# A change to a kernel

A Trainium2 kernel in Tile for eight cores. Each change is traced through the code before it is run; then its result is given, and at the end why.

## The inputs

From the reference program:

~~~python
D_MODEL = 2048
BATCH = 1
SEQ = 256
DEPTH = 1
D_CONV = 512
N_CONV_GROUPS = 4
D_ATT = 1024
N_HEADS = 8
HEAD_DIM = 128
D_CFM = 512
N_CFM_GROUPS = 4
D_MIX = D_CONV + D_ATT + D_CFM
D_IN = 3 * D_CONV + 3 * D_ATT + 2 * D_CFM
SHORT_CONV_W = 3
CFM_CONV_W = 31
MOBA_BLOCK = 256
MOBA_TOPK = 3
Q_CHUNK = 64
N_GROUPS = 4
EXPERTS_PER_GROUP = 8
N_EXPERTS = N_GROUPS * EXPERTS_PER_GROUP
TOPK_IN_GROUP = 2
D_EXPERT = 512
ROW_BLOCK = 128
EPS = 1e-6
NEG = -1e30
kernel_name = 'hymba_parallel_conv_moba_conformer_hmoe'
_drawn_inputs = setup_float32
def setup_float32(seed: int = 0) -> dict:
    key = jax.random.key(0)
    ks = jax.random.split(key, 20)
    L, D = DEPTH, D_MODEL
    def nrm(k, shape, scale):
        return jax.random.normal(k, shape, jnp.float32) * scale
    return {
        'x': nrm(ks[0], (BATCH, SEQ, D), 1.0),
        'norm1_g': 1.0 + nrm(ks[1], (L, D), 0.01),
        'w_in': nrm(ks[2], (L, D, D_IN), D ** -0.5),
        'conv_a_w': nrm(ks[3], (L, SHORT_CONV_W, D_CONV), SHORT_CONV_W ** -0.5),
        'conv_c_w': nrm(ks[4], (L, CFM_CONV_W, D_CFM), CFM_CONV_W ** -0.5),
        'conv_c_b': nrm(ks[5], (L, D_CFM), 0.01),
        'ln_c_g': 1.0 + nrm(ks[6], (L, D_CFM), 0.01),
        'ln_c_b': nrm(ks[7], (L, D_CFM), 0.01),
        'w_out': nrm(ks[8], (L, D_MIX, D), D_MIX ** -0.5),
        'norm2_g': 1.0 + nrm(ks[9], (L, D), 0.01),
        'router_g_w': nrm(ks[10], (L, D, N_GROUPS), D ** -0.5),
        'router_g_b': nrm(ks[11], (L, N_GROUPS), 0.01),
        'router_e_w': nrm(ks[12], (L, D, N_EXPERTS), D ** -0.5),
        'router_e_b': nrm(ks[13], (L, N_EXPERTS), 0.01),
        'w_gate': nrm(ks[14], (L, N_EXPERTS, D, D_EXPERT), D ** -0.5),
        'w_up': nrm(ks[15], (L, N_EXPERTS, D, D_EXPERT), D ** -0.5),
        'w_down': nrm(ks[16], (L, N_EXPERTS, D_EXPERT, D), D_EXPERT ** -0.5),
        'final_g': 1.0 + nrm(ks[17], (D,), 0.01),
    }
def setup_float32(seed=0):
    import zlib
    import numpy as np
    out = dict(_drawn_inputs(seed))
    spreads = {}
    factors = {'norm1_g': 2.909,
     'conv_c_b': 3.441,
     'ln_c_g': 14.004,
     'ln_c_b': 49.054,
     'norm2_g': 3.218,
     'router_g_b': 8.883,
     'router_e_b': 19.693,
     'final_g': 180.779}
    for name, (base, spread) in spreads.items():
        noise = np.random.default_rng([zlib.crc32(name.encode()), seed]).standard_normal(out[name].shape)
        drawn = base * np.exp(spread * noise) if base else spread * noise
        out[name] = __import__('jax').numpy.asarray(drawn.astype(out[name].dtype))
    for name, factor in factors.items():
        out[name] = (out[name] * factor).astype(out[name].dtype)
    return out
def setup_inputs():
    return {k: jnp.asarray(v).astype(jnp.bfloat16) for k, v in setup_float32(0).items()}
~~~

## The kernel

This version passes the check below. Parts that the changes do not touch are left out, as marked.

~~~python
import numpy as np
import concourse.bass as bass
from concourse import mybir
from concourse.libnrt import PhysicalAddress, get_dma_mask_from_physical, logical_to_physical_core_id
BF = mybir.dt.bfloat16
F16 = mybir.dt.float16
F32 = mybir.dt.float32
ALU = mybir.AluOpType
ACTF = mybir.ActivationFunctionType
AX = mybir.AxisListType
AXES = ("core_a", "core_b", "hbm")
EPS = 1e-6
C = 64
C0 = 64
NE = 4
NB = 3
def input_shard_spec():
    return {
        "conv_a_w": (None, None, AXES),
        "conv_c_w": (None, None, AXES),
        "conv_c_b": (None, AXES),
        "ln_c_g": (None, AXES),
        "ln_c_b": (None, AXES),
        "w_out": (None, None, AXES),
        "router_g_w": (None, AXES, None),
        "router_e_w": (None, AXES, None),
        "w_gate": (None, AXES, None, None),
        "w_up": (None, AXES, None, None),
        "w_down": (None, AXES, None, None),
    }
def _core_of_rank(arm, rank):
    phys = logical_to_physical_core_id(arm.logical - arm.logical % 8 + rank, arm.node_id_4)
    return PhysicalAddress.from_phys(phys), get_dma_mask_from_physical(arm.pa.phys, phys)
def _consts(nc):
    p = np.arange(128)
    grp = (p[:, None] // 4 == p[None, :] // 4).astype(np.float32) / 2048
    slope = np.zeros((8, 128, 2), np.float32)
    for r in range(8):
        slope[r, :, 0] = 2.0 ** (-(r + 1))
        slope[r, :, 1] = 32 * r
    return (
        nc.inline_tensor(grp.astype(np.float32), name="ktab_f"),
        nc.inline_tensor(slope.reshape(1024, 2), name="ktab_slope"),
    )
def kernel(tc, ins, outs):
    nc = tc.nc
    out = outs[0][0]
    tab_f, tab_slope = _consts(nc)
    sy, act, dve, pool_e, pe = nc.sync, nc.scalar, nc.vector, nc.gpsimd, nc.tensor
    stream = []
    def load(out_ap, in_ap, units=10):
        i = sy.dma_start(out=out_ap, in_=in_ap)
        size = 1
        for d in out_ap.shape:
            size *= d
        total = size = -(-size // 65536)
        for prev, psize in reversed(stream):
            total += psize
            if total > units:
                tc.add_manual_dep(
                    i.ins,
                    prev.ins.name,
                    mybir.DependencyInfo(mybir.DependencyClass.Sync, mybir.DependencyReason.DATA),
                    reason="stream depth",
                )
                break
        stream.append((i, size))
    with (
        tc.sbuf_pool(name="const", bufs=1) as cst,
        tc.sbuf_pool(name="wts", bufs=1) as wp,
    ):
        st_lg = cst.tile([128, 2, 37], F32, name="lg")
        xn_all = cst.tile([128, 2, 8, 256], BF, name="xn_all")
        identb = cst.tile([128, 128], BF, name="identb")
        tri = cst.tile([128, 128], BF, name="tri")
        sel = cst.tile([128, 16], BF, name="sel")
        iota_all = cst.tile([128, C], BF, name="iota_all")
        iota = cst.tile([128, C], BF, name="iota")
        identf = cst.tile([128, 128], F32, name="identf")
        grpf = cst.tile([128, 128], F32, name="grpf")
        own = cst.tile([128, 2, 32], BF, name="own")
        slope = cst.tile([128, 2], F32, name="slope")
        gT2 = cst.tile([128, 16], F32, name="gT2")
        rbias = cst.tile([128, 36], BF, name="rbias")
        gf = cst.tile([128, 512], BF, name="gf")
        onesb = cst.tile([128, 128], BF, name="onesb")
        onesf = cst.tile([128, 128], F32, name="onesf")
        x_sb = wp.tile([128, 2, 2048], BF, name="x_sb", tag="Xg0")
        xv = ins["x"][0].rearrange("(c p) d -> p c d", p=128)
        w12 = wp.tile([128, 16, 256], BF, name="w12", tag="Xg3")
        win = ins["w_in"][0].rearrange("(k p) c -> p k c", p=128)
        def load_x(q):
            load(x_sb[:, :, 512 * q : 512 * q + 512], xv[:, :, 512 * q : 512 * q + 512])
        def load_w12(q):
            load(w12[:, 4 * q : 4 * q + 4], win[:, 4 * q : 4 * q + 4, bass.ds(sec_sp, 256)])
        load_x(0)
        load_x(1)
        load_x(2)
        load_x(3)
        pid_sp = sy.partition_id()
        par_sp, duo_sp = pid_sp % 2, pid_sp // 2
        sec_sp = par_sp * 512 + duo_sp % 2 * 4096 + pid_sp // 4 * 256 + 512
        load_w12(0)
        load_w12(1)
        load_w12(2)
        load_w12(3)
        pid_dve = dve.partition_id()
        par_dve = pid_dve % 2
        par_pe = pe.partition_id() % 2
        pid_pool = pool_e.partition_id()
        epst = cst.tile([128, 1], F32, name="epst")
        act.preload_act_table_set("natural_log_exp_and_others")
        pool_e.memset(onesb[:], 1.0)
        pool_e.affine_select(out=identb[:], in_=onesb[:], pattern=[[-1, 128]], compare_op=ALU.is_equal, fill=0.0, base=0, channel_multiplier=1)
        pool_e.memset(epst[:], EPS)
        def rsqrt(dst, src, scale, part=slice(0, 128)):
            act.activation(dst, src, ACTF.Ln, bias=epst[part], scale=scale)
            act.activation(dst, dst, ACTF.Exp, scale=-0.5)
        pool_e.memset(onesf[:], 1.0)
        pool_e.tensor_copy(identf[:], identb[:])
        def load_expert(e, slot, depth=10, nk=2):
            gs = ins["w_gate"][0, e].rearrange("(p k) f -> p k f", p=128)
            us = ins["w_up"][0, e].rearrange("(p k) f -> p k f", p=128)
            ds_ = ins["w_down"][0, e].rearrange("(k p) f -> p k f", p=128)
            gt, dt_ = [], []
            for q in range(4):
                g = wp.tile([128, 2, 4, 512], BF, name="wgu", tag=f"{slot}g{q}")
                gt.append(g)
                for s in range(0, 4, nk):
                    k0 = 4 * q + s
                    load(g[:, 0, s : s + nk, :], gs[:, k0 : k0 + nk], depth)
                    load(g[:, 1, s : s + nk, :], us[:, k0 : k0 + nk], depth)
            for q in range(4):
                d = wp.tile([128, 4, 512], BF, name="wd", tag=f"{slot}d{q}")
                dt_.append(d)
                for s in range(0, 4, nk):
                    if e == 3 and q == 3:
                        load(d[:, :, 128 * s : 128 * s + 256], ds_[:, :, 512 * q + 128 * s : 512 * q + 128 * s + 256])
                    else:
                        load(d[:, s : s + nk], ds_[:, s : s + nk, 512 * q : 512 * q + 512], depth)
            return gt, dt_
        with tc.sbuf_pool(name="pa", bufs=1) as pa, tc.psum_pool(name="psd", bufs=1) as pd, tc.psum_pool(name="psa", bufs=7) as psp:
            def bank():
                return psp.tile([128, 512], F32, name="bk", tag="bk")
            def bankb():
                return psp.tile([128, 1024], BF, name="bkb", tag="bk")
            ln_src = pa.tile([1, 512], F32, name="ln_src")
            ln_dst = pa.tile([8, 512], F32, name="ln_dst")
            ac_src = pa.tile([128, 2, 256], BF, name="ac_src")
            ac_dst = pa.tile([128, 8, 2, 256], BF, name="ac_dst")
            yb_src = pa.tile([128, 256], F16, name="yb_src")
            yb_dst = pa.tile([128, 8, 256], F16, name="yb_dst")
            st_src = pa.tile([128, 2, 37], F32, name="st_src")
            st_dst = pa.tile([128, 8, 2, 37], F32, name="st_dst")
            xn_src = pa.tile([128, 2, 256], BF, name="xn_src")
            kvq = pa.tile([128, 3, 256], F32, name="kvq")
            t12 = pa.tile([128, 2, 256], F32, name="t12")
            cc_ctx = tc.collective(
                replica_groups=[list(range(8))],
                shared_outs=[ln_dst[:], ac_dst[:], yb_dst[:], st_dst[:], xn_all[:], kvq[:], t12[:]],
                sems=8,
            )
            cc = cc_ctx.__enter__()
            s_ln, s_ya, s_yb, s_st, s_xn, s_yc, s_pr, s_qd = cc.sems
            gv = pa.tile([16, 128], BF, name="gv")
            act.dma_start(out=gv[:], in_=ins["norm1_g"][0].rearrange("(k p) -> k p", p=128))
            wq = wp.tile([128, 8, 256], BF, name="wq", tag="Xd0")
            wx = [wp.tile([128, 8, 256], BF, name="wx_", tag=f"Xd{1 + h}") for h in range(2)]
            wb = wp.tile([128, 16, 64], BF, name="wb", tag="Xd3")
            for dst, off, wid in (
                (wb[:], 0, 64),
                (None, 2560, 256),
                (wq, 1536, 256),
# ... lines 174 to 185 left out
            cw = pa.tile([31, 128], BF, name="cw")
# ... lines 187 to 189 left out
            cvec = pa.tile([128, 3], BF, name="cvec")
# ... lines 191 to 193 left out
            rwa = pa.tile([128, 2, 4], BF, name="rwa")
            rwb = pa.tile([128, 2, 32], BF, name="rwb")
            pool_e.dma_start(out=rwa[:], in_=ins["router_g_w"][0].rearrange("(p m) e -> p m e", p=128))
            pool_e.dma_start(out=rwb[:], in_=ins["router_e_w"][0].rearrange("(p m) e -> p m e", p=128))
            rrow = pa.tile([1, 36], BF, name="rrow")
            pool_e.dma_start(out=rrow[:, 0:4], in_=ins["router_g_b"][0:1, :])
            pool_e.dma_start(out=rrow[:, 4:36], in_=ins["router_e_b"][0:1, :])
            g2l = pa.tile([128, 18], BF, name="g2l")
# ... lines 202 to 206 left out
            gT = pa.tile([128, 16], F32, name="gT")
            cwT = pa.tile([128, 31], F32, name="cwT")
            cvf = pa.tile([128, 5], F32, name="cvf")
            R = pa.tile([128, 256], F32, name="R")
            hi = wp.tile([128, 16, 256], BF, name="hi", tag="Xg1")
            lo = wp.tile([128, 16, 256], BF, name="lo", tag="Xg2")
            scr = wp.tile([128, 2048], BF, name="scr", tag="Bd3")
            scr2 = wp.tile([128, 2048], BF, name="scr2", tag="Bd2")
            bias = pa.tile([128, 2, 256], F32, name="bias")
            g2f = pa.tile([128, 2], F32, name="g2f")
            rwg = pa.tile([128, 2, 36], F32, name="rwg")
            xl = pa.tile([128, 2, 256], BF, name="xl")
            xl_flat = xl[:].rearrange("p a b -> p (a b)")
            wac = pa.tile([128, 8, 256], BF, name="wac")
            wyb = pa.tile([128, 8, 256], BF, name="wyb")
# ... lines 222 to 228 left out
            def fpa(name, w=256):
                return pa.tile([128, w], F32, name=name)
            ms = tc.manual_schedule(engines={mybir.EngineType.PE, mybir.EngineType.Activation, mybir.EngineType.DVE, mybir.EngineType.Pool})
            ms.__enter__()
            cbuf = wp.tile([128, 4, 256], F32, name="cbuf", tag="Bd1")
            zbuf = wp.tile([128, 1024], F32, name="zbuf", tag="Bd0")
            zp, dr = zbuf[:, 0:286], zbuf[:, 512:768]
            pT = pa.tile([128, 2, 256], F32, name="pT")
# ... lines 237 to 245 left out
            dps = pd.tile([128, 512], F32, name="dps")
            def warm(n):
                for _ in range(n):
                    pe.matmul(dps[:, 0:128], onesb[:], onesb[:], start=True, stop=True)
            def warm512(n):
                for _ in range(n):
                    pe.matmul(dps[:], onesb[:], xl_flat, start=True, stop=True)
# ... lines 253 to 258 left out
            def xpose(k):
                xt = bankb()
                for c in range(2):
                    pe.transpose(xt[:, c * 128 : c * 128 + 128], x_sb[:, c, 128 * k : 128 * k + 128], identb[:])
                act.activation(hi[:, k], xt[:, 0:256], ACTF.Copy, scale=gT[:, k : k + 1])
                dve.scalar_tensor_tensor(lo[:, k], xt[:, 0:256], gT[:, k : k + 1], hi[:, k], ALU.mult, ALU.subtract)
            def pstep(ps, w, k, mcols=128):
                pe.matmul(ps[0:mcols, 0:256], w[:, k], hi[:, k], start=(k == 0), stop=False)
                pe.matmul(ps[0:mcols, 0:256], w[:, k], lo[:, k], start=False, stop=(k == 15))
            p2 = bank()
            ss = pa.tile([128, 2, 4], F32, name="ss")
            rstd = pa.tile([128, 2], F32, name="rstd")
            rstdq = pa.tile([128, 2], F32, name="rstdq")
            def square(q):
                cols = slice(512 * q, 512 * q + 512)
                act.activation(scr[:, cols], x_sb[:, 0, cols], ACTF.Square, accum_out=ss[:, 0, q : q + 1])
                dve.scalar_tensor_tensor(scr2[:, cols], x_sb[:, 1, cols], 1.0, x_sb[:, 1, cols], ALU.mult, ALU.mult, accum_out=ss[:, 1, q : q + 1])
            LAG = 5
# ... lines 277 to 325 left out
            qbuf = wp.tile([128, 4, 256], F32, name="qbuf", tag="Bd3")
            pair_src, qT, vT = qbuf[:, 0:2], qbuf[:, 2], qbuf[:, 3]
            px = {}
            pq = {}
            def q_part(who, col, ks):
                for k in ks:
                    for i, t in enumerate((hi, lo)):
                        pe.matmul(pq[who][:, 0:256], wq[:, k, bass.ds(col, 128)], t[:, bass.ds(par_pe * 8 + k, 1)], start=(k + i == 0), stop=(k + i == 8))
# ... lines 334 to 342 left out
            v = pa.tile([128, 2, 128], F32, name="v")
            sc = [bank(), bank()]
            def value(c):
                pv = bank()
                pe.transpose(pv[:, 0:128], vT[:, 128 * c : 128 * c + 128], identf[:])
                return pv
# ... lines 349 to 351 left out
            sm = pa.tile([128, 2, 256], F32, name="sm")
            mx = pa.tile([128, 2, 3], F32, name="mx")
            ND = 20
# ... lines 355 to 389 left out
            xnT = pa.tile([128, 2, 256], F32, name="xnT")
            idx = xnT[:, 0, 0:64].rearrange("p (c m) -> p c m", c=2)
            pool_e.iota(iota_all[:], [[1, C]], base=1, channel_multiplier=0, allow_small_or_imprecise_dtypes=True)
            pool_e.affine_select(out=iota[:], in_=iota_all[:], pattern=[[-1, C]], compare_op=ALU.is_ge, fill=-1000.0, base=C0 - 1, channel_multiplier=0)
            pool_e.affine_select(out=tri[:], in_=onesb[:], pattern=[[1, 128]], compare_op=ALU.is_ge, fill=0.0, base=-1, channel_multiplier=-1)
            pool_e.iota(idx, [[128, 2], [-1, 32]], base=0, channel_multiplier=1, allow_small_or_imprecise_dtypes=True)
# ... lines 396 to 406 left out
            def bstep(k):
                pe.matmul(p3[0:64, 0:256], wb[:, k], hi[:, k], start=(k == 0), stop=(k == 15))
                pe.matmul(p3[64:128, 0:256], wb[:, k], lo[:, k], start=(k == 0), stop=(k == 15))
# ... lines 410 to 497 left out
        with (
            tc.sbuf_pool(name="pb", bufs=1) as pb,
            tc.psum_pool(name="psf", bufs=1) as psf,
            tc.psum_pool(name="psg", bufs=1) as psg,
            tc.psum_pool(name="psb", bufs=5) as psp,
        ):
            def bank():
                return psp.tile([128, 512], F32, name="bk", tag="bk")
            def bankb():
                return psp.tile([128, 1024], BF, name="bkb", tag="bk")
# ... lines 508 to 516 left out
            rstd2 = cst.tile([128, 2], F32, name="rstd2")
            rsqrt(rstd2[:], lg[:, :, 36], 1.0)
            for c in range(2):
                dve.scalar_tensor_tensor(lg[:, c, 0:36], lg[:, c, 0:36], rstd2[:, c : c + 1], rbias[:], ALU.mult, ALU.add)
            gm = cst.tile([128, 2, 1], F32, name="gm")
            dve.tensor_reduce(gm[:], lg[:, :, 0:4], AX.X, ALU.max)
            eg = cst.tile([128, 2, 4], F32, name="eg")
            dve.tensor_tensor(eg[:], lg[:, :, 0:4], gm[:].to_broadcast([128, 2, 4]), ALU.subtract)
            pen = cst.tile([128, 2, 4], F32, name="pen")
            dve.tensor_scalar(pen[:], eg[:], 0.0, -1e30, ALU.is_lt, ALU.mult)
            act.activation(eg[:], eg[:], ACTF.Exp)
            le = cst.tile([128, 2, 32], F32, name="le")
            mx8 = cst.tile([128, 2, 8], F32, name="mx8")
            for c in range(2):
                dve.tensor_tensor(
                    le[:, c].rearrange("p (g e) -> p g e", g=4),
                    lg[:, c, 4:36].rearrange("p (g e) -> p g e", g=4),
                    pen[:, c, :, None].to_broadcast([128, 4, 8]),
                    ALU.add,
                )
                dve.max(mx8[:, c], le[:, c])
            lel = cst.tile([128, 2, NE], F32, name="lel")
            dve.tensor_copy(lel[:], le[:, :, bass.ds(pid_dve * NE, NE)])
            m1 = cst.tile([128, 2, NE], F32, name="m1")
            m2 = cst.tile([128, 2, NE], F32, name="m2")
            A = cst.tile([128, 2, NE], F32, name="A")
            Ab = cst.tile([128, 2, NE], BF, name="Ab")
            G = cst.tile([128, 2, NE], F32, name="G")
            bc = [128, 2, NE]
            dve.tensor_tensor(m1[:], lel[:], mx8[:, :, 0:1].to_broadcast(bc), ALU.is_equal)
            dve.tensor_tensor(m2[:], lel[:], mx8[:, :, 1:2].to_broadcast(bc), ALU.is_equal)
            dve.tensor_tensor(m2[:], m2[:], m1[:], ALU.is_gt)
            dve.tensor_tensor(Ab[:], m1[:], m2[:], ALU.add)
            dve.tensor_tensor(A[:], m1[:], m2[:], ALU.add)
            pp = bank()
            pe.matmul(pp[:, 0:NE], tri[:], Ab[:, 0], start=True, stop=True)
            pe.matmul(pp[:, NE : 2 * NE], onesb[:], Ab[:, 0], start=True, stop=False)
            pe.matmul(pp[:, NE : 2 * NE], tri[:], Ab[:, 1], start=False, stop=True)
            pos = cst.tile([128, 2, NE], F32, name="pos")
            dve.scalar_tensor_tensor(
                pos[:].rearrange("p c e -> p (c e)"), pp[:, 0 : 2 * NE], 1.0, A[:].rearrange("p c e -> p (c e)"), ALU.add, ALU.mult
            )
            P = pb.tile([128, 2, NE, C], BF, name="P")
            GPd = pb.tile([128, 2, 3, 2, C], BF, name="GPd")
            for c in range(2):
                for e in range(NE):
                    (pool_e if c and e > 1 else dve).tensor_scalar(P[:, c, e], iota[:], pos[:, c, e : e + 1], rstd2[:, c : c + 1], ALU.is_equal, ALU.mult)
            pe.matmul(pp[:, 2 * NE : 3 * NE], onesb[:], Ab[:, 0], start=True, stop=False)
            pe.matmul(pp[:, 2 * NE : 3 * NE], onesb[:], Ab[:, 1], start=False, stop=True)
            gate_tiles = []
            def gates():
                pg = cst.tile([128, 2, 1], F32, name="pg")
                dve.tensor_reduce(pg[:], eg[:], AX.X, ALU.add)
                e2 = cst.tile([128, 2, 1], F32, name="e2")
                dve.tensor_tensor(e2[:], mx8[:, :, 1:2], mx8[:, :, 0:1], ALU.subtract)
                act.activation(e2[:], e2[:], ACTF.Exp)
                gg = cst.tile([128, 2, 2], F32, name="gg")
                dve.scalar_tensor_tensor(gg[:, :, 0:1], e2[:], 1.0, pg[:], ALU.add, ALU.mult)
                dve.reciprocal(gg[:, :, 0:1], gg[:, :, 0:1])
                dve.tensor_tensor(gg[:, :, 1:2], gg[:, :, 0:1], e2[:], ALU.mult)
                dve.tensor_tensor(m1[:], m1[:], gg[:, :, 0:1].to_broadcast(bc), ALU.mult)
                dve.tensor_tensor(m2[:], m2[:], gg[:, :, 1:2].to_broadcast(bc), ALU.mult)
                dve.tensor_tensor(G[:], m1[:], m2[:], ALU.add)
                cmax = cst.tile([128, 1], F32, name="cmax")
                cint = cst.tile([128, 1], mybir.dt.int32, name="cint")
                pos_x = cst.tile([128, 2, NB, NE], F32, name="pos_x")
                g_x = cst.tile([128, 2, NB, NE], F32, name="g_x")
                dve.tensor_reduce(cmax[:], pp[:, 2 * NE : 3 * NE], AX.X, ALU.max)
                dve.tensor_copy(cint[:], cmax[:])
                for b in range(NB):
                    pool_e.tensor_scalar(pos_x[:, :, b], pos[:], -float(C0 + C * b), None, ALU.add)
                    pool_e.tensor_copy(g_x[:, :, b], G[:])
                gate_tiles.extend((G, cint, pos_x, g_x))
            h2T = pb.tile([128, 16, NE, C], BF, name="h2T")
            xnf = xn_all[:].rearrange("p c r f -> p c (r f)")
            fin = psf.tile([128, 512], F32, name="fin")
            fin2 = psf.tile([128, 512], F32, name="fin2")
            for j in range(4):
                for c in range(2):
                    pe.matmul(
                        fin[32 * j : 32 * j + 32, :],
                        own[:, c],
                        xnf[:, c, 512 * j : 512 * j + 512],
                        start=(c == 0),
                        stop=True,
                        tile_position=(0, 32 * j),
                        skip_group_check=True,
                    )
            xown = pb.tile([128, 512], BF, name="xown")
            for k in range(16):
                if k == 6:
                    gates()
                hp_ = bank()
                for c in range(2):
                    pe.matmul(hp_[:, 0 : NE * C], xnf[:, c, bass.DynSlice(k, 128, step=16)], P[:, c].rearrange("p e s -> p (e s)"), start=(c == 0), stop=(c == 1))
                dst = h2T[:, k].rearrange("p e s -> p (e s)")
                if k % 2 == 0 or k == 9:
                    act.activation(dst, hp_[:, 0 : NE * C], ACTF.Copy, scale=gT2[:, k : k + 1])
                else:
                    dve.tensor_scalar(dst, hp_[:, 0 : NE * C], gT2[:, k : k + 1], None, ALU.mult)
            act.copy(xown[:], fin[:])
            G, cint, pos_x, g_x = gate_tiles
            for c in range(2):
                for e in range(2):
                    pool_e.tensor_scalar(GPd[:, c, 0, e], iota[:], pos[:, c, e : e + 1], G[:, c, e : e + 1], ALU.is_equal, ALU.mult)
                for e in range(2, NE):
                    pool_e.tensor_scalar(GPd[:, c, e - 1], iota[:, None, :].to_broadcast([128, 2, C]), pos[:, c, e : e + 1], G[:, c, e : e + 1], ALU.is_equal, ALU.mult)
            gpt = pb.tile([128, 3, 256], BF, name="gpt")
            ms.__exit__(None, None, None)
            ms = tc.manual_schedule(engines=order)
            ms.__enter__()
            def by_owner(ap, order):
                return ap.rearrange(f"p {order} -> p c s a", c=2, s=8, a=16)
            y01 = pb.tile([128, 4, 512], BF, name="y01")
            y_sb = pb.tile([128, 2, 4, 256], BF, name="y_sb")
            def gate(gu, tag="hT0"):
                sg = pb.tile([128, 256], F32, name="sg")
                sl = act.activation(sg[:], gu[:, 0:256], ACTF.Silu)
                hb = pb.tile([128, 256], BF, name="hb", tag="b" + tag)
                dve.tensor_tensor(hb[:], sg[:], gu[:, 256:512], ALU.mult)
                return hb, sl, tag
            def turn(hb_):
                hb, sl, tag = hb_
                ht = bankb()
                for fi in range(2):
                    pe.transpose(ht[:, 128 * fi : 128 * fi + 128], hb[:, 128 * fi : 128 * fi + 128], identb[:])
                hT = pb.tile([128, 2, 2, C], BF, name="hT", tag=tag)
                dve.tensor_copy(hT[:].rearrange("p a b s -> p (a b s)"), ht[:, 0:256])
                return hT, sl
            def activate(gu, tag="hT0"):
                return turn(gate(gu, tag))
            def gu_step(gu, lhs, rhs, k):
                for h in range(2):
                    pe.matmul(gu[64 * h : 64 * h + 64, :], lhs, rhs[:, :, 256 * h : 256 * h + 256], start=(k == 0), stop=(k == 15))
            def gate_up_mm(e, gu=None, ks=range(16)):
                wgt, _ = experts[e]
                gu = gu or bank()
                for k in ks:
                    gu_step(gu, h2T[:, k, e], wgt[k // 4][:, :, k % 4], k)
                return gu
            def down(w, hT, dst, i):
                yp = bank()
                for f in range(4):
                    h, fi = f // 2, f % 2
                    for dh in range(2):
                        pe.matmul(yp[64 * dh : 64 * dh + 64, 0:256], hT[:, fi, h], w[:, f, 256 * dh : 256 * dh + 256], start=(f == 0), stop=(f == 3))
                if i % 2:
                    act.copy(dst, yp[:, 0:256])
                else:
                    dve.tensor_copy(dst, yp[:, 0:256])
            hb0 = gate(gate_up_mm(0, psg.tile([128, 512], F32, name="gu0", tag="g")))
            gu1 = gate_up_mm(1, ks=range(0, 8))
            gps2 = bankb()
            for e in range(3):
                for c in range(2):
                    pe.transpose(gps2[:, e * 256 + c * 128 : e * 256 + c * 128 + 128], GPd[:, c, e].rearrange("p u s -> p (u s)"), identb[:])
            for e in range(3):
                act.copy(by_owner(gpt[:, e], "(c s a)"), by_owner(gps2[:, 256 * e : 256 * e + 256], "(s c a)"))
            gate_up_mm(1, gu1, range(8, 16))
            hTs = [turn(hb0)[0]]
            hb1 = gate(gu1, "hT1")
            gu2 = gate_up_mm(2, ks=range(0, 8))
            hTs.append(turn(hb1)[0])
            for q in range(4):
                yp = bank()
                for f in range(4):
                    h, fi = f // 2, f % 2
                    for e in range(2):
                        pe.matmul(yp[64 * e : 64 * e + 64, :], hTs[e][:, fi, h], experts[e][1][q][:, f], start=(f == 0), stop=(f == 3))
                if q % 2:
                    act.copy(y01[:, q], yp[:])
                else:
                    dve.tensor_copy(y01[:, q], yp[:])
            gate_up_mm(2, gu2, range(8, 16))
            hb2 = gate(gu2, "hT1")
            sel4 = pb.tile([128, 4, 2, 128], BF, name="sel4")
            pool_e.memset(sel4[:], 0.0)
            for j in range(4):
                for c in range(2):
                    pool_e.tensor_copy(sel4[:, j, c, 64 * c : 64 * c + 64].rearrange("p (i j) -> p i j", j=4)[:, :, j], sel[:])
            perm = pb.tile([128, 128], BF, name="perm")
            pool_e.tensor_copy(perm[:].rearrange("p (i j) -> p j i", j=4), identb[:].rearrange("p (j i) -> p j i", j=4))
            extra = wp.tile([128, 2, 2048], BF, name="extra", tag="Bg3")
            pool_e.memset(extra[:], 0.0)
            ms.__exit__(None, None, None)
            load_max = nc.values_load(cint[0:1, 0:1], min_val=0, max_val=256, skip_runtime_bounds_check_because="a count of 256 tokens")
            with tc.If(load_max > C0, preferred_fallthrough_block=False):
                with tc.For_i(0, NB, 1) as b, tc.For_i(0, NE, 1) as e:
                    i = b * NE + e
                    sel_x = pb.tile([128, 2, 2], F32, name="sel_x")
                    dve.tensor_copy(sel_x[:, :, 0:1], pos_x[:].rearrange("p c b e -> p c (b e)")[:, :, bass.ds(i, 1)])
                    dve.tensor_copy(sel_x[:, :, 1:2], g_x[:].rearrange("p c b e -> p c (b e)")[:, :, bass.ds(i, 1)])
                    px = pb.tile([128, 2, C], BF, name="px")
                    gx = pb.tile([128, 2, 2, C], BF, name="gx")
                    for c in range(2):
                        dve.tensor_scalar(px[:, c], iota_all[:], sel_x[:, c, 0:1], rstd2[:, c : c + 1], ALU.is_equal, ALU.mult)
                        dve.tensor_scalar(
                            gx[:, c], iota_all[:, None, :].to_broadcast([128, 2, C]), sel_x[:, c, 0:1], sel_x[:, c, 1:2], ALU.is_equal, ALU.mult
                        )
                    gxt = pb.tile([128, 256], BF, name="gxt")
                    gxp = bankb()
                    for c in range(2):
                        pe.transpose(gxp[:, 128 * c : 128 * c + 128], gx[:, c].rearrange("p u s -> p (u s)"), identb[:])
                    act.copy(by_owner(gxt[:], "(c s a)"), by_owner(gxp[:, 0:256], "(s c a)"))
                    gs = ins["w_gate"][0, bass.ds(e, 1)].rearrange("o (p k) f -> p (o k) f", p=128)
                    us = ins["w_up"][0, bass.ds(e, 1)].rearrange("o (p k) f -> p (o k) f", p=128)
                    ds_ = ins["w_down"][0, bass.ds(e, 1)].rearrange("o (k p) f -> p (o k) f", p=128)
                    hz = pb.tile([128, 512], BF, name="hz")
                    dve.memset(hz[:], 0.0)
                    gu = bank()
                    pe.matmul(gu[:], hz[:, 0:128], hz[:], start=True, stop=True, skip_group_check=True)
                    with tc.For_i(0, 8, 1) as k2:
                        wx = wp.tile([128, 2, 2, 512], BF, name="wx", tag="Bd0")
                        pool_e.dma_start(out=wx[:, :, 0, :], in_=gs[:, bass.ds(k2 * 2, 2)])
                        pool_e.dma_start(out=wx[:, :, 1, :], in_=us[:, bass.ds(k2 * 2, 2)])
                        gsel = pb.tile([128, 2], F32, name="gsel")
                        dve.tensor_copy(gsel[:], gT2[:, bass.ds(k2 * 2, 2)])
                        hx = pb.tile([128, 2, C], BF, name="hx")
                        for kk in range(2):
                            hp_ = bank()
                            for c in range(2):
                                pe.matmul(hp_[:, 0:C], xnf[:, c, bass.DynSlice(k2 * 2 + kk, 128, step=16)], px[:, c], start=(c == 0), stop=(c == 1))
                            dve.tensor_scalar(hx[:, kk], hp_[:, 0:C], gsel[:, kk : kk + 1], None, ALU.mult)
                        for kk in range(2):
                            for h in range(2):
                                pe.matmul(
                                    gu[64 * h : 64 * h + 64, :], hx[:, kk], wx[:, kk, :, 256 * h : 256 * h + 256], start=False, stop=True, skip_group_check=True
                                )
                    hT, _ = activate(gu)
                    with tc.For_i(0, 4, 1) as qx:
                        dx = wp.tile([128, 4, 512], BF, name="dx", tag="Bd2")
                        pool_e.dma_start(out=dx[:], in_=ds_[:, :, bass.ds(qx * 512, 512)])
                        yx = pb.tile([128, 256], BF, name="yx")
                        down(dx, hT, yx[:], 1)
                        xb = [bank(), bank()]
                        for c in range(2):
                            for dh in range(2):
                                hs = slice(64 * dh, 64 * dh + 64)
                                pe.matmul(
                                    xb[dh][:, 256 * c : 256 * c + 256],
                                    gxt[hs, 128 * c : 128 * c + 128],
                                    yx[hs],
                                    start=(c == 0),
                                    stop=True,
                                    skip_group_check=True,
                                )
                        for dh in range(2):
                            o = extra[:, :, bass.ds(qx * 512 + 256 * dh, 256)]
                            dve.tensor_tensor(o, xb[dh][:].rearrange("p (c f) -> p c f", c=2), o, ALU.add)
            ms = tc.manual_schedule(engines=order)
            ms.__enter__()
            def scatter01(banks, q):
                for c in range(2):
                    for dh in range(2):
                        pe.matmul(
                            banks[dh][:, 256 * c : 256 * c + 256],
                            gpt[:, 0, 128 * c : 128 * c + 128],
                            y01[:, q, 256 * dh : 256 * dh + 256],
                            start=(c == 0),
                            stop=True,
                            skip_group_check=True,
                        )
            def scatter(banks, e, q, off, w, first):
                for c in range(2):
                    for dh in range(2):
                        hs = slice(64 * dh, 64 * dh + 64)
                        pe.matmul(
                            banks[dh][:, w * c : w * c + w],
                            gpt[hs, e - 1, 128 * c : 128 * c + 128],
                            y_sb[hs, e - 2, q, off : off + w],
                            start=(first[dh] and c == 0),
                            stop=True,
                            skip_group_check=True,
                        )
            gu3 = psg.tile([128, 512], F32, name="gu3", tag="g")
            accs = [[bank(), bank()]]
            scatter01(accs[0], 0)
            hT2, _ = turn(hb2)
            def evac(q):
                scatter(accs[q], 2, q, 0, 256, (False, False))
                for dh in range(2):
                    o = extra[:, :, 512 * q + 256 * dh : 512 * q + 256 * dh + 256]
                    dve.tensor_tensor(o, accs[q][dh][:].rearrange("p (c f) -> p c f", c=2), o, ALU.add)
            down(experts[2][1][0], hT2, y_sb[:, 0, 0], 1)
            accs.append([bank(), bank()])
            scatter01(accs[1], 1)
            evac(0)
            down(experts[2][1][1], hT2, y_sb[:, 0, 1], 1)
            gate_up_mm(3, gu3, range(0, 4))
            evac(1)
            for q in (2, 3):
                accs.append([bank(), bank()])
                scatter01(accs[q], q)
                down(experts[2][1][q], hT2, y_sb[:, 0, q], 1)
                gate_up_mm(3, gu3, range(4 * q - 4, 4 * q))
                evac(q)
            ms.__exit__(None, None, None)
            rs_dst = wp.tile([128, 4, 2, 512], BF, name="rs_dst", tag="Bg0")
            rs_src = wp.tile([128, 4, 2, 512], BF, name="rs_src", tag="Bg1")
            fall = wp.tile([128, 8, 512], BF, name="fall", tag="Bg2")
            fo = pb.tile([128, 512], BF, name="fo")
            pool_e.memset(fall[:], 0.0)
            with tc.collective(
                replica_groups=[list(range(8))],
                shared_outs=[rs_dst[:], fall[:]],
                sems=13,
            ) as cc:
                f1 = pb.tile([128, 2], F32, name="f1")
                ms = tc.manual_schedule(engines=order)
                ms.__enter__()
                gu = gate_up_mm(3, gu3, range(12, 16))
                fs = pb.tile([128, 512], BF, name="fs")
                fg = pb.tile([128, 512], F32, name="fg")
                pieces = [(q, 0, 512) for q in range(3)] + [(3, 0, 256), (3, 256, 256)]
                def start3(i):
                    q, off, wid = pieces[i]
                    w = wid // 2
                    col = 512 * q + off
                    acc = [bank(), bank()]
                    if i >= 1:
                        pe.matmul(acc[0][:, 0 : 2 * w], identb[:], extra[:, :, col : col + w], start=True, stop=True, skip_group_check=True)
                    return acc
                def down3(i, acc):
                    q, off, wid = pieces[i]
                    w = wid // 2
                    wd = experts[3][1][q]
                    yp = bank() if i % 2 else psg.tile([128, 512], F32, name="yp3", tag="g")
                    for f in range(4):
                        h, fi = f // 2, f % 2
                        for dh in range(2):
                            pe.matmul(
                                yp[64 * dh : 64 * dh + 64, 0:w], hT[:, fi, h], wd[:, f, off + w * dh : off + w * dh + w], start=(f == 0), stop=(f == 3)
                            )
                    act.copy(y_sb[:, 1, q, off // 2 : off // 2 + w], yp[:, 0:w])
                def view(t, i):
                    q, off, wid = pieces[i]
                    return t[:, q].rearrange("p c f -> p (c f)")[:, 2 * off : 2 * off + 2 * wid].rearrange("p (c f) -> p c f", c=2)
                def fold(i):
                    j, off, wid = pieces[i]
                    dst = view(rs_dst, i)
                    for h in range(off // 256, (off + wid) // 256):
                        for c in range(2):
                            pe.matmul(
                                halves[h], sel4[:, j, c], dst[:, c, 256 * h - off : 256 * h - off + 256], start=False, stop=True, skip_group_check=True
                            )
                accs = [start3(0), start3(1)]
                def warm(n):
                    for _ in range(n):
                        pe.matmul(accs[0][0][:], onesb[:], xnf[:, 0, 0:512], start=True, stop=True, skip_group_check=True)
                hb3 = gate(gu)
                warm(1)
                hT, sl = turn(hb3)
                warm(1)
                halves = (fin[:, 0:256], fin2[:, 0:256])
                for h in range(2):
                    pe.matmul(halves[h], perm[:], xown[:, 256 * h : 256 * h + 256], start=True, stop=True, skip_group_check=True)
                ld = act.preload_act_table_set("sqrt_and_others")
                tc.add_manual_dep(
                    ld.ins, sl.ins.name, mybir.DependencyInfo(mybir.DependencyClass.NoSync, mybir.DependencyReason.DATA), reason="table order"
                )
                down3(0, accs[0])
                for i, (q, off, wid) in enumerate(pieces):
                    w = wid // 2
                    col = 512 * q + off
                    acc = accs[i]
                    if i >= 1 and i < 4:
                        accs.append(start3(i + 1))
                    if i < 4 and i != 2:
                        down3(i + 1, accs[i + 1])
                    scatter(acc, 3, q, off // 2, w, (i < 1, True))
                    if i == 2:
                        down3(i + 1, accs[i + 1])
                    src, dst = view(rs_src, i), view(rs_dst, i)
                    for dh in range(2):
                        o, a = src[:, :, w * dh : w * dh + w], acc[dh][:, 0 : 2 * w].rearrange("p (c f) -> p c f", c=2)
                        if dh == 0 and i >= 1:
                            act.copy(o, a)
                        else:
                            dve.tensor_tensor(o, a, extra[:, :, col + w * dh : col + w * dh + w], ALU.add)
                    n = cc.remote_dma_broadcast_einops(
                        dst, src, remote_sem=cc.sems[i], rearrange="R (S a) c f -> S (R a) c f", sizes={"a": 16}
                    )
                    cc.wait_inc(cc.sems[i], n, acquire=[dst])
                for i in range(5):
                    fold(i)
                fb = bank()
                for h in range(2):
                    act.activation(fs[:, 256 * h : 256 * h + 256], halves[h], ACTF.Square, accum_out=f1[:, h : h + 1])
                    dve.tensor_tensor(fg[:, 256 * h : 256 * h + 256], halves[h], gf[:, 256 * h : 256 * h + 256], ALU.mult)
                for h in range(2):
                    pe.matmul(fb[:, 0:1], grpf[:], f1[:, h : h + 1], start=(h == 0), stop=(h == 1))
                r3 = pb.tile([128, 1], F32, name="r3")
                act.activation(r3[:], fb[:, 0:1], ACTF.Sqrt, bias=epst[:])
                dve.reciprocal(r3[:], r3[:])
                dve.tensor_scalar(fo[:, 0:320], fg[:, 0:320], r3[:], None, ALU.mult)
                act.activation(fo[:, 320:512], fg[:, 320:512], ACTF.Copy, scale=r3[:])
                ms.__exit__(None, None, None)
                for arm in tc.SwitchCoreId([mybir.EngineType.Pool]):
                    rank = arm.logical % 8
                    dst, mask = _core_of_rank(arm, 0)
                    if rank:
                        cc.remote_dma(fall[:, rank], fo[:], remote_sem=cc.sems[5 + rank], pid=dst.pnc, routing_id=dst.rid, dma_engine_mask=mask)
                    if rank == 0:
                        for r in range(1, 8):
                            cc.wait_inc(cc.sems[5 + r], _core_of_rank(arm, r)[1].bit_count(), acquire=[fall[:, r]])
                ov = out.rearrange("(r i) (j f) -> r (i j) f", r=8, j=4)
                for r in range(8):
                    eng = act if r % 2 else sy
                    eng.dma_start(out=ov[r], in_=fall[:, r] if r else fo[:])
~~~

## The check

Each version is built for the chip and then run in the instruction-level simulator with its race detector on. The run must end, and the outputs must be finite and agree with the reference within bounds. A version can fail by a data race, a semaphore race, a deadlock, NaN or inf, wrong values, a read of memory that it has not written, or a refusal by the build. The simulator fills memory that was never written with NaN and refuses most reads of bytes that still belong to an earlier tile. Tile gives a tile its slot at its first write; tiles of one tag take their slots in the order in which the code first writes them, while other ready work may be reordered; a deadlock over slots is found when the kernel is built.

## Change 1, to the kernel above

~~~diff
--- before.py
+++ after.py
@@ -11,7 +11,7 @@
 AXES = ("core_a", "core_b", "hbm")
 EPS = 1e-6
 C = 64
-C0 = 64
+C0 = 16
 NE = 4
 NB = 3
 def input_shard_spec():
@@ -687,8 +687,6 @@
                     act.copy(y01[:, q], yp[:])
                 else:
                     dve.tensor_copy(y01[:, q], yp[:])
-            gate_up_mm(2, gu2, range(8, 16))
-            hb2 = gate(gu2, "hT1")
             sel4 = pb.tile([128, 4, 2, 128], BF, name="sel4")
             pool_e.memset(sel4[:], 0.0)
             for j in range(4):
@@ -765,6 +763,8 @@
                             dve.tensor_tensor(o, xb[dh][:].rearrange("p (c f) -> p c f", c=2), o, ALU.add)
             ms = tc.manual_schedule(engines=order)
             ms.__enter__()
+            gate_up_mm(2, gu2, range(8, 16))
+            hb2 = gate(gu2, "hT1")
             def scatter01(banks, q):
                 for c in range(2):
                     for dh in range(2):
~~~

### Trace

1. Hunks in order. Hunk 1: `C0` 64 to 16. It enters `base=C0 - 1` of `iota`, the offset `-float(C0 + C * b)` of `pos_x`, and `load_max > C0`. Hunk 2: the second half of expert 2's gate/up and `hb2 = gate(gu2, "hT1")` leave their place before `sel4`. Hunk 3: the same two lines stand after the `tc.If`, first in the new manual schedule. Touched: `gu2` (tag `bk`, 5 slots), `sg`, `bhT1`, `h2T`, expert 2's `wgu` tiles.

2. Ranks. `pos` is (strict prefix count + 1) times `A`: 1, 2, 3 and so on for chosen tokens, 0 otherwise. `iota` keeps slot s while 15 - s >= 0, so values 1..16 stay and slots 16..63 hold -1000. Rank 16 matches slot 15; rank 17 matches nothing in `P` and `GPd`. For b=0, `pos_x` = pos - 16, so rank 17 becomes 1; b=1 subtracts 80, b=2 subtracts 144, whose last rank is 208. Every rank 1..208 is covered once, and unchosen tokens become negative, never equal to 1..64.

3. Are ranks 209..256 lost? With 256 tokens, two choices each and 32 experts, the mean count is 16. The router biases have spread about 0.09 and 0.2, against logits of a normed row times norm2_g. No count near 208 is plausible. The mean does mean that many cores have an expert above 16, so the `If` body will run.

4. Body, index i = b*4+e: 0 first, 5 in the middle (b=1, e=1), 11 last. `pos_x` flattened as (b e) gives the same i. `px` carries `rstd2` as `P` does; `gx` carries G, doubled over u, so `gxt` has slots on partitions 0-63 and 64-127.

5. Gate/up there: the zero matmul with `hz` starts all 128 partitions and 512 columns of `gu`, so the bits are set and the `start=False` matmuls add. For k2=0, 3, 7 the rows are k=0/1, 6/7, 14/15; `DynSlice(k2 * 2 + kk, 128, step=16)` picks d = 16p+k, matching `(p k)` of the weights and `gT2`. The right side is 2 by 256 = 512 columns, one bank.

6. Down: `hT[:, fi, h]` with f=2h+fi matches `(k p)` rows. Each `xb[dh]` starts at c=0; the Trainium skill's PSUM page says a start clears the bits of the whole bank, so c=1 finds its columns clear and overwrites. The two row halves write separate banks. `extra` was zeroed by Pool before the `If`, and `evac` adds into it, so the overflow is not lost. Later pieces read `extra` once for each dh, by `identb` or by `ALU.add`.

7. Does `gu2` survive the body? It now stays allocated with k=0..7 summed. Of 5 slots 4 remain. The body's peak: `gu` plus two `hp_` = 3, or `yp` plus two `xb` = 3, with `gxp` and `ht` brief. No slot cycle. A start in the body clears bits only in its own bank, and `gu2`'s bank belongs to a live tile, so k=8 adds onto the right sum.

8. Are the weights for k=8..15 still there? The body writes `Bd0` and `Bd2`, and `extra` takes `Bg3`. The calls of `load_expert` are left out. In the version that passes, `experts[2][1][0..3]` are read after the body, so expert 2's down tiles cannot hold `Bd0`/`Bd2` without a slot deadlock there. With slots passed per expert (`tag=f"{slot}g{q}"`), its `g` tiles are not B either. `h2T` is read for expert 3 later still, so it lives.

9. Names: the body rebinds `gu`, `hT`, `px`, `wx`, but not `gu2` or `hTs`. `activate(gu)` uses `hT0`/`bhT0`; the earlier holder of `hT0` was read by the `y01` matmuls, that of `bhT0` by the transposes of `turn(hb0)`. `hb2` now takes `bhT1` after the body, after `hb1`'s transposes. `hb2` is bound before `turn(hb2)`.

10. After the body the PE order is `gu2` k=8..15, `scatter01`, `turn(hb2)`. Banks: `gu2` 1, `accs[0]` 2, `ht` 1, `yp` 1 make 5; `accs[1]` needs two more. `gate(gu2)` has freed one before `ht` can be written, and `ht` goes after its copy. No later instruction is needed for either release, so this closes.

11. Cores now arrive at the second collective at different times. Its targets `rs_dst` (`Bg0`) and `fall` (`Bg2`) are not written by the body, and they are declared in `shared_outs`; how the collective holds early senders is not printed. The waits count fixed `n`, unaffected by skew.

12. Weighed: no fault is found. The riskiest access is the k=8 accumulation into `gu2` across the runtime branch; `gu2 = gate_up_mm(2, ks=range(0, 8))` with its later readers keeps that slot live. What remains open is the fallback loop's execution in full and the unseen slot calls. The forecast is a pass.

Verdict before the run: it passes the check (chance of passing: 75 in 100).

### Result

The version deadlocked.

~~~text
concourse.bass_interp.DeadlockException: Deadlock detected!
Tile bkb_2048 (needed by I-2013, BassTileConditionalBlock from kernel.py::701) is waiting for a slot of tag 'bk' of pool 'psb' (bufs=5); only 1 of that tag's slots is held (by bk_1929), but this control-flow block can't start until as many are free as its body uses.
If the tiles on a line above must be live at the same time, raise bufs= for their tag or give some of them another tag.
Core 0, ins I-2147, InstActivation from kernel.py::634 deadlocked waiting for instruction I-2087, InstActivation from kernel.py::634 to start in instruction I-2147
Core 0, ins I-2149, InstTensorTensor from kernel.py::636 deadlocked waiting for instruction I-2147, InstActivation from kernel.py::634 to complete in instruction I-2149
Core 0, ins I-2153, InstMatmult from kernel.py::771 deadlocked waiting for instruction I-2091, InstMatmult from kernel.py::642 to start in instruction I-2153
Core 0, ins I-2153, InstMatmult from kernel.py::771 deadlocked waiting for instruction I-2123, InstMatmult from kernel.py::753 to start in instruction I-2153
Core 0, ins I-2154, InstMatmult from kernel.py::771 deadlocked waiting for instruction I-2153, InstMatmult from kernel.py::771 to start in instruction I-2154
Core 0, ins I-2155, InstMatmult from kernel.py::771 deadlocked waiting for instruction I-2091, InstMatmult from kernel.py::642 to start in instruction I-2155
Core 0, ins I-2155, InstMatmult from kernel.py::771 deadlocked waiting for instruction I-2154, InstMatmult from kernel.py::771 to start in instruction I-2155
Core 0, ins I-2155, InstMatmult from kernel.py::771 deadlocked waiting for instruction I-2123, InstMatmult from kernel.py::753 to start in instruction I-2155
Core 0, ins I-2156, InstMatmult from kernel.py::771 deadlocked waiting for instruction I-2154, InstMatmult from
~~~

## Trying a fix

The message says the conditional block of line 701 cannot start: `bkb_2048`, likely `gxp`, needs a slot of `bk` in `psb` (bufs=5), and `bk_1929` holds one. The block wants all slots its body uses free at entry. The body writes `gxp`, `gu`, two `hp_`, `ht`, `yp` and two `xb`, eight tiles rotating over all 5 slots, so 4 free are too few; step 7's peak of 3 is not the measure. The held tile is `gu2`: the change moved `gate_up_mm(2, gu2, range(8, 16))` and its `gate` below the `If`, and that `gate`'s activation (I-2147, line 634) waits for the body's activation of line 634 (I-2087) to start, so the slot is not released before the block. The printed lines, cut at the end, follow from this. One cure is to let `gu2` live outside `bk`. PSUM has 8 banks, already 2+1+5, so bufs=6 is impossible; tag `g` of `psg` is idle between `gu0` and `gu3`.

~~~diff
--- before.py
+++ after.py
@@ -676,5 +676,5 @@
             hTs = [turn(hb0)[0]]
             hb1 = gate(gu1, "hT1")
-            gu2 = gate_up_mm(2, ks=range(0, 8))
+            gu2 = gate_up_mm(2, psg.tile([128, 512], F32, name="gu2", tag="g"), range(0, 8))
             hTs.append(turn(hb1)[0])
             for q in range(4):
~~~

`gu0` is released by its `gate` before `gu2` is first written, and `gu3` is first written after `gate(gu2, "hT1")`, so the single `g` slot passes in order. The body never takes `g`, and all 5 `bk` slots are free at its start; no bank is added. What remains is the fallback body, which now likely runs, with its numerics and its skew between cores, and the left-out weight slots. These risks are moderate; a pass is expected. Chance of passing: 83 in 100.

The patched version passed the check.

The run confirms that moving `gu2` to tag `g` removes the cycle and that both parts of the change pass together; the patched version was not run on a chip. The patch cures the fault, gives up no part of the change and adds no ordering that the printed PE order lacked: on PE, `turn(hb0)` already precedes `gu2`, and `turn(hb2)` precedes `gu3`. No run tested `C0 = 16` alone. That `bkb_2048` is `gxp` stays a likely reading.

## Why change 1 failed

The rule comes from the message: a conditional block "can't start until as many are free as its body uses". How the body's tiles are counted is not printed, but the block waits with 4 slots free, so it demands all 5. Before the change, `gate(gu2, "hT1")` stood ahead of the `tc.If`, so no `bk` tile of the surrounding code was live across it.

On a chip. The build stops while the instructions are being ordered, so no program exists and nothing reaches a chip.

The trace in hindsight. Step 7 visited the right place and closed it wrongly: "Of 5 slots 4 remain. The body's peak: `gu` plus two `hp_` = 3 ... No slot cycle." It counted only the peak of live tiles, as for straight-line code. It did not ask what must be free before the conditional block can begin. Eight `bk` tiles in the printed body against `bufs=5` made even a single tile held across `tc.If(load_max > C0, ...)` worth questioning.

Step 10 counted banks after the block, a point that the failing version never reaches. Steps 2 to 6 on `C0 = 16` are not contradicted: the patched version keeps that value and passes. The printed result does not say whether the body of the block ran on any core. Step 12 named the right access but let the slot's survival settle it, when keeping a `bk` slot across the block is the fault.

To carry over. When a change carries a pool tile across a Tile conditional block, check whether the body uses the same tag. Count the slots that the block needs free at its start, not only the body's peak of live tiles.
